# A change to a kernel

A Trainium2 kernel in raw Bass. Each change is traced through the code before it is run; then its result is given, and at the end why.

## The inputs

From the reference program:

~~~python
D_MODEL = 1024
BATCH = 1
SEQ = 512
DEPTH = 2
N_MEM = 256
N_MIXERS = 2
N_GLA = (DEPTH + 1) // 2
N_CONV = DEPTH // 2
GLA_HEADS = 4
GLA_DK = 128
GLA_DV = 256
GLA_QK = GLA_HEADS * GLA_DK
GLA_V = GLA_HEADS * GLA_DV
GLA_GATE_RANK = 16
GLA_GATE_NORM = 16.0
GLA_CHUNK = 64
CONV_CH = D_MODEL
CONV_WIDTH = 31
MEM_HEADS = 4
MEM_DH = 128
MEM_W = MEM_HEADS * MEM_DH
D_FF = 2816
ALPHA = (2 * DEPTH) ** 0.25
BETA = (8 * DEPTH) ** -0.25
LN_EPS = 1e-5
RMS_EPS = 1e-6
GLA_IN = 2 * GLA_QK + 2 * GLA_V + GLA_GATE_RANK + MEM_W
GLA_OUT_IN = GLA_V + MEM_W
CONV_IN = 2 * CONV_CH + MEM_W
CONV_OUT_IN = CONV_CH + MEM_W
kernel_name = "hybrid_gla_conformer_deepnorm_memory"
_drawn_inputs = setup_inputs
def setup_inputs(seed: int = 0) -> dict:
    key = jax.random.key(seed)
    ks = jax.random.split(key, 20)
    nrm = lambda k, shape, s: jax.random.normal(k, shape, jnp.float32) * s
    return {
        "x": nrm(ks[0], (BATCH, SEQ, D_MODEL), 1.0),
        "mem": nrm(ks[1], (BATCH, N_MEM, D_MODEL), 1.0),
        "ln_g": 1.0 + nrm(ks[2], (DEPTH, 3, D_MODEL), 0.01),
        "ln_b": nrm(ks[3], (DEPTH, 3, D_MODEL), 0.01),
        "ffn1_w_gu": nrm(ks[4], (DEPTH, D_MODEL, 2 * D_FF), D_MODEL ** -0.5),
        "ffn1_w_down": nrm(ks[5], (DEPTH, D_FF, D_MODEL), BETA * D_FF ** -0.5),
        "ffn2_w_gu": nrm(ks[6], (DEPTH, D_MODEL, 2 * D_FF), D_MODEL ** -0.5),
        "ffn2_w_down": nrm(ks[7], (DEPTH, D_FF, D_MODEL), BETA * D_FF ** -0.5),
        "mem_w_kv": nrm(ks[8], (DEPTH, D_MODEL, 2 * MEM_W), D_MODEL ** -0.5),
        "gla_w_in": nrm(ks[9], (N_GLA, D_MODEL, GLA_IN), D_MODEL ** -0.5),
        "gla_w_gate2": nrm(ks[10], (N_GLA, GLA_GATE_RANK, GLA_QK), GLA_GATE_RANK ** -0.5),
        "gla_b_gate": nrm(ks[11], (N_GLA, GLA_QK), 0.01),
        "gla_g_onorm": 1.0 + nrm(ks[12], (N_GLA, GLA_DV), 0.01),
        "gla_w_out": nrm(ks[13], (N_GLA, GLA_OUT_IN, D_MODEL), BETA * GLA_OUT_IN ** -0.5),
        "conv_w_in": nrm(ks[14], (N_CONV, D_MODEL, CONV_IN), D_MODEL ** -0.5),
        "conv_w_dw": nrm(ks[15], (N_CONV, CONV_WIDTH, CONV_CH), CONV_WIDTH ** -0.5),
        "conv_b_dw": nrm(ks[16], (N_CONV, CONV_CH), 0.01),
        "conv_ln_g": 1.0 + nrm(ks[17], (N_CONV, CONV_CH), 0.01),
        "conv_ln_b": nrm(ks[18], (N_CONV, CONV_CH), 0.01),
        "conv_w_out": nrm(ks[19], (N_CONV, CONV_OUT_IN, D_MODEL), BETA * CONV_OUT_IN ** -0.5),
    }
def setup_inputs(seed=0):
    import zlib
    import numpy as np
    out = dict(_drawn_inputs(seed))
    spreads = {}
    factors = {'gla_w_gate2': 3.108,
     'gla_b_gate': 24.252,
     'gla_g_onorm': 55.629,
     'conv_b_dw': 8.0,
     'conv_ln_g': 53.668,
     'conv_ln_b': 54.165,
     'mem': 3.328,
     'mem_w_kv': 3.24}
    for name, (base, spread) in spreads.items():
        noise = np.random.default_rng([zlib.crc32(name.encode()), seed]).standard_normal(out[name].shape)
        drawn = base * np.exp(spread * noise) if base else spread * noise
        out[name] = __import__('jax').numpy.asarray(drawn.astype(out[name].dtype))
    for name, factor in factors.items():
        out[name] = (out[name] * factor).astype(out[name].dtype)
    return out
~~~

## The kernel

This version passes the check below. Parts that the changes do not touch are left out, as marked.

~~~python
from contextlib import ExitStack
import concourse.bass as bass
from concourse import mybir
ALU = mybir.AluOpType
ACT = mybir.ActivationFunctionType
F32 = mybir.dt.float32
F32R = mybir.dt.float32r
I32 = mybir.dt.int32
AX_X = mybir.AxisListType.X
P = 128
SEQ = 512
D = 1024
DK = D // P
TB = SEQ // P
# ... lines 15 to 18 left out
HEADS = 4
DKH = 128
CHUNK = 64
NCH = SEQ // CHUNK
RANK = 16
WIDTH = 31
PAD = WIDTH - 1
# ... lines 26 to 31 left out
GLA_SCALE = DKH ** -0.5
# ... lines 33 to 54 left out
GLU_EVAC = [2, 4, 6, 8, 14, 16, 18, 20]
LATE = 3
TAPS_K = [8, 8, 7, 7]
DIAG_PAIR = [3, 5, 7]
PE_TAPS = sum(TAPS_K)
PLAIN = 2
PER_FFN = 2 * FK - 2 * PLAIN
# ... lines 62 to 67 stand in the diff
HALVED = [6, 4, 6, 6, DK, 4, 6]
UNIT = [0, 2, 4, 6, 8, 9, 11]
HALF = SEQ // 2
def before(counts):
    return [sum(counts[:i]) for i in range(len(counts))]
Y_BASE = before(HALVED)
ACC_BASE = before([d - 1 for d in HALVED])
# ... lines 75 to 88 left out
def tokens(ln, h):
    return slice(0, SEQ) if HALVED[ln] == DK else slice(HALF * h, HALF * h + HALF)
def blocks(ln, h):
    return range(TB) if HALVED[ln] == DK else range(2 * h, 2 * h + 2)
# ... lines 93 to 98 left out
def build(nc, a, out):
# ... lines 100 to 102 left out
    with ExitStack() as ctx:
        def sem(name):
            return ctx.enter_context(nc.semaphore(name))
        def views(*specs):
            got = []
            with ExitStack() as part:
                for n, (name, shape, dt) in enumerate(specs):
                    got.append(part.enter_context(nc.sbuf_tensor(name, shape, dt)))
            return got
# ... lines 112 to 121 left out
        exp_last = sb("exp_last", [P, HEADS, NCH])
# ... lines 123 to 125 left out
        ex1_hi, ex1_lo, s12_0 = views(
# ... lines 127 to 131 left out
        diag_tmp, = views(("diag_tmp", [P, 8, 2 * P], F32R))
        early_raw, early_hi, early_lo = views(
# ... lines 134 to 142 left out
        xin, mem_in, mem_hi, mem_lo, kv_t, kv_v, rows_in, dw_in = views(
            ("xin", [P, TB, D], F32), ("mem_in", [P, MB, D], F32),
# ... lines 145 to 147 left out
        h_hi, h_lo = views(("h_hi", [P, FK, SEQ], F32R), ("h_lo", [P, FK, SEQ], F32R))
        ex0_hi, ex0_lo, t_hi, t_lo, hid = views(
            ("ex0_hi", [P, 3, 4, P], F32R), ("ex0_lo", [P, 3, 4, P], F32R),
            ("t_hi", [P, 4, 4, HALF], F32R), ("t_lo", [P, 4, 4, HALF], F32R), ("hid", [P, FK, SEQ], F32))
        *_, s12_1 = views(("h_hi_7", [P, FK, SEQ], F32R), ("h_7", [P, FK - 2, SEQ], F32), ("s12_1", [P, 2, 4, P], F32))
        *_, p5_copy = views(("h_hi_8", [P, FK, SEQ], F32R), ("h_8", [P, FK, SEQ], F32), ("p5_copy", [P, HALF], F32))
        qkv, mo_hi_g, mo_lo_g, qm_g, bk, ke, v_tok = views(
            ("qkv", [P, 16, SEQ], F32), ("mo_hi_g", [P, HEADS, SEQ], F32R), ("mo_lo_g", [P, HEADS, SEQ], F32R),
# ... lines 156 to 162 stand in the diff
        conv_in, _, qm_c, mo_hi_c, mo_lo_c, kv_c, pp_c, c_lo, cin_hi, cin_lo = views(
            ("conv_in", [P, DK, PAD + SEQ], F32), ("align_c", [P, SEQ - DK * PAD % SEQ], F32), ("qm_c", [P, HEADS, SEQ], F32),
            ("mo_hi_c", [P, HEADS, SEQ], F32R), ("mo_lo_c", [P, HEADS, SEQ], F32R),
            ("kv_c", [P, 2048], F32), ("pp_c", [P, 2048], F32), ("c_lo", [P, DK, SEQ], F32R),
            ("cin_hi", [P, 2, PAD + SEQ], F32R), ("cin_lo", [P, 2, PAD + SEQ], F32R))
        _, _, a_spare_c = views(("conv_in2", [P, DK * PAD + SEQ - DK * PAD % SEQ + DK * SEQ], F32), ("mo_qm2", [P, 12 * SEQ], F32),
                                ("a_spare_c", [P, 2, 8, 256], F32R))
        c_hi, = views(("c_hi", [P, DK, SEQ], F32R))
        _, _, b_hi_c, _, b_lo_c = views(("conv_in3", [P, DK, PAD + SEQ], F32), ("align_c3", [P, SEQ - DK * PAD % SEQ], F32),
                                        ("b_hi_c", [P, 8, 256], F32R), ("held_c3", [P, 2 * HEADS * SEQ + 4096 + DK * SEQ], F32R),
                                        ("b_lo_c", [P, 8, 256], F32R))
        out_tok = raw[:, :, :, :].rearrange("p s k n -> p (s k n)").rearrange("p (k b e) -> p k b e", k=DK, b=TB)
# ... lines 175 to 180 left out
        att_mask, reset, exp_a, exp_b, gate_t = usum, qsum, shift, delta, rstd
        att = [att0[:, :, :], sq[0].rearrange("p (b i) -> p b i", b=TB)]
# ... lines 183 to 190 left out
        bank = [ctx.enter_context(nc.psum_tensor(f"bank{i}", [P, SEQ], F32)) for i in range(8)]
        ex_hi, ex_lo, s12 = [ex0_hi, ex1_hi], [ex0_lo, ex1_lo], [s12_0, s12_1]
        s4 = sq[1].rearrange("p (k n) -> p k n", k=4)
        x11, x12 = u[:, 0:4, 0:HALF], u[:, 0:4, HALF:SEQ]
        x21, x22 = u[:, 4:8, 0:HALF], u[:, 4:8, HALF:SEQ]
        T_SUM = [(x11, x12, x11), (x12, x12, x22), (x22, x22, x11), (x21, x21, x22)]
        spare_hi, spare_lo = xhi[:, :, HALF:SEQ], xlo[:, :, HALF:SEQ]
        def a_spare(ln):
            return a_spare_g if ln == LN_GLA_OUT else a_spare_c
        def mean_at(ln):
            return bank[6][:, :] if HALVED[ln] == DK else bank[5][:, HALF:SEQ]
        rows_loaded, first_loaded, consts, gate_w_loaded = (
            sem(n) for n in ("rows_loaded", "first_loaded", "consts", "gate_w_loaded"))
        x_loaded = [sem("x_loaded0"), sem("x_loaded1")]
        mem_loaded = [sem("mem_loaded0"), sem("mem_loaded1")]
        raw_loaded = [sem("raw_loaded0"), sem("raw_loaded1")]
        hi_ready, lo_ready, w_used = sem("hi_ready"), sem("lo_ready"), sem("w_used")
        tr_done, tr_evac = sem("tr_done"), sem("tr_evac")
        mem_hi_ready, mem_ready = sem("mem_hi_ready"), sem("mem_ready")
        kv_evac, kv_stored, kv_loaded, first_hi, first_lo = (
            sem(n) for n in ("kv_evac", "kv_stored", "kv_loaded", "first_hi", "first_lo"))
        silu_done, mul_done, h_hi_done, h_done = (
            sem(n) for n in ("silu_done", "mul_done", "h_hi_done", "h_done"))
        y_even, y_evac, res_done, u0_ready, u_acc, q_acc, sq_done = (
            sem(n) for n in ("y_even", "y_evac", "res_done", "u0_ready", "u_acc", "q_acc", "sq_done"))
        shift_mm, shift_ready, stats_mm, stat_step, var_ready, rs_ready, rstd_diag, mean_mm, rstd_mm = (
            sem(n) for n in ("shift_mm", "shift_ready", "stats_mm", "stat_step", "var_ready",
                             "rs_ready", "rstd_diag", "mean_mm", "rstd_mm"))
        y_half, u_half, sq_half, q_half = (sem(n) for n in ("y_half", "u_half", "sq_half", "q_half"))
        centred, normed, affine_done, x_hi_ready, x_ready = (
            sem(n) for n in ("centred", "normed", "affine_done", "x_hi_ready", "x_ready"))
        gla_evac, z_mm, gate_act, gate_in, gate_chain, exps, prods = (
            sem(n) for n in ("gla_evac", "z_mm", "gate_act", "gate_in", "gate_chain",
                             "exps", "prods"))
        scores_mm, max_done, neg_max_done, p_exp, inv_done, p_norm, pt_mm, pt_evac, mo_mm, mo_hi_done, mo_done = (
            sem(n) for n in ("scores_mm", "max_done", "neg_max_done", "p_exp", "inv_done", "p_norm",
                             "pt_mm", "pt_evac", "mo_mm", "mo_hi_done", "mo_done"))
# ... lines 228 to 233 stand in the diff
                             "y_ready", "y_hi_done", "y_done", "gla_masks"))
        diag_built, diag_stored = sem("diag_built"), sem("diag_stored")
        diag_loaded = [sem("diag_loaded0"), sem("diag_loaded1")]
        early_loaded, early_hi_done, early_done, early_stored = (
            sem(n) for n in ("early_loaded", "early_hi_done", "early_done", "early_stored"))
        conv_lo_loaded = [sem("conv_lo_loaded0"), sem("conv_lo_loaded1")]
        w_sum, ex_hi_ready, ex_lo_ready, part_mm, part_done, t_sum, t_hi_ready, t_ready = (
            sem(n) for n in ("w_sum", "ex_hi_ready", "ex_lo_ready", "part_mm", "part_done", "t_sum", "t_hi_ready", "t_ready"))
        conv_evac, glu_done, taps_done, conv_pad, tap_split, cin_hi_done, cin_done = (
            sem(n) for n in ("conv_evac", "glu_done", "taps_done", "conv_pad", "tap_split",
                             "cin_hi_done", "cin_done"))
        fin_mm, fin_act, fin_dve, out_stored = (sem(n) for n in ("fin_mm", "fin_act", "fin_dve", "out_stored"))
        gain_loaded, fin_rows, rows_centred, b_hi_done = (
            sem(n) for n in ("gain_loaded", "fin_rows", "rows_centred", "b_hi_done"))
        second_loaded, second_hi, second_lo = (sem(n) for n in ("second_loaded", "second_hi", "second_lo"))
        third_hi, third_lo, fin_pool = sem("third_hi"), sem("third_lo"), sem("fin_pool")
        block = ctx.enter_context(nc.Block())
        @block.sync
        def _(sp):
# ... lines 253 to 261 left out
            def ffn(f):
# ... lines 263 to 269 left out
                if f == 0:
                    for i in range(FK // 2):
# ... lines 272 to 277 left out
                        if i - 1 in DIAG_PAIR:
                            diagonal_store(3 + DIAG_PAIR.index(i - 1))
# ... lines 280 to 338 left out
            def load_parameters():
                r0 = 0
                for name, rows in (("ln_g", DEPTH * 3 * DK), ("ln_b", DEPTH * 3 * DK), ("conv_b_dw", DK),
# ... lines 342 to 345 left out
                    sp.dma_start(rows_in[r0:r0 + rows, :], src).then_inc(rows_loaded, 16)
# ... lines 347 to 432 left out
        def _(pool):
# ... lines 434 to 470 left out
            def weight_sums(f, i, s):
# ... lines 472 to 477 left out
                nc.gpsimd.tensor_tensor(s12[s][:, 0], a21, a22, ALU.add).then_inc(w_sum, 1)
                pool.wait_ge(w_sum, 4 * q + 1)
                nc.gpsimd.tensor_tensor(s12[s][:, 1], s12[s][:, 0], a11, ALU.add).then_inc(w_sum, 1)
                nc.gpsimd.tensor_tensor(a21, a21, a11, ALU.add).then_inc(w_sum, 1)
# ... lines 482 to 484 left out
                nc.gpsimd.tensor_tensor(s4, a12, s12[s][:, 1], ALU.add).then_inc(w_sum, 1)
# ... lines 486 to 496 left out
            lo_of(0, range(DK), slice(0, SEQ), xlo, xhi)
# ... lines 498 to 501 left out
            def diagonal(i):
# ... lines 503 to 506 left out
                for t in range(2):
                    last = nc.gpsimd.tensor_tensor(
                        diag_tmp[:, 0:kc, t * P:(t + 1) * P],
                        ident[:, :].rearrange("p (a c) -> p a c", a=1).to_broadcast([P, kc, P]),
                        values[:, sum(TAPS_K[:g]):sum(TAPS_K[:g]) + kc, t:t + 1].to_broadcast([P, kc, P]), ALU.mult)
# ... lines 512 to 515 left out
            for i in range(PLAIN, FK // 2):
                weight_sums(0, i, 0)
                weight_sums(0, i, 1)
                if i in DIAG_PAIR:
                    diagonal(3 + DIAG_PAIR.index(i))
            for d in (6, 7):
                diagonal(d)
            norm(LN_FFN[0])
            nc.gpsimd.memset(att_mask, 1.0).then_inc(gla_masks, 1)
            pool.wait_ge(gla_masks, 1)
# ... lines 526 to 533 stand in the diff
                nc.gpsimd.tensor_tensor(whi[:, s, 0:4, RANK:2 * RANK], raw[:, s, 0:4, 0:RANK],
                                        whi[:, s, 0:4, 0:RANK].bitcast(F32), ALU.subtract).then_inc(lo_ready, 1)
            split_lo(GLA_N + 5, 1, after_dve=True)
            with pool.Fori(1, 5) as i:
                split_lo(GLA_N + 4 + 2 * i, 0)
                split_lo(GLA_N + 5 + 2 * i, 1)
            split_lo_blocks(GLA_N + 14, 0)
# ... lines 541 to 575 left out
            rows = out_tok[:, 0:4, 2, :]
            nc.gpsimd.tensor_tensor(rows, rows, rs[:, 2:3].rearrange("p (a b) -> p a b", a=1).to_broadcast([P, 4, P]),
                                    ALU.mult).then_inc(fin_pool, 1)
            pool.wait_ge(fin_pool, 1)
            nc.gpsimd.tensor_tensor(rows, rows, offset[0].rearrange("p (k e) -> p k e", k=4), ALU.add).then_inc(fin_pool, 1)
        @block.scalar
        def _(act):
            def split_hi(turn, s, kc=8, width=256, late=False, used=None):
# ... lines 584 to 589 left out
                if late:
# ... lines 591 to 760 left out
            def probs_back(m, h):
# ... lines 762 to 766 left out
                nc.scalar.copy(probs_t[:, 0, :], bank[6][:, :]).then_inc(pt_evac, 1)
                if m == 1:
                    act.wait_ge(pt_mm, 2 * g + 2)
                    nc.scalar.copy(probs_t[:, 1, :], bank[7][:, :]).then_inc(pt_evac, 1)
# ... lines 771 to 828 left out
            def gates():
                for h in range(HEADS):
                    act.wait_ge(gate_in, h + 1)
                    nc.scalar.activation(gate_exp[h], bk[:, h, :], ACT.Abs).then_inc(gate_act, 1)
# ... lines 833 to 838 left out
            def decays(h):
                b_h = bk[:, h, :]
# ... lines 841 to 998 left out
        def _(dve):
# ... lines 1000 to 1092 left out
            def add_sum(ln, d):
                dve.wait_ge(y_evac, Y_BASE[ln] + d + 1)
                if isinstance(d, int) and d == 1:
                    dve.wait_ge(u0_ready, ln + 1)
                    nc.vector.tensor_tensor(usum, u[:, 0, :], u[:, 1, :], ALU.add).then_inc(u_acc, 1)
                else:
                    dve.wait_ge(u_acc, ACC_BASE[ln] + d - 1)
                    nc.vector.tensor_tensor(usum, usum, blk(u, d), ALU.add).then_inc(u_acc, 1)
            def add_square(ln, d, t):
                dve.wait_ge(sq_done, Y_BASE[ln] + d + 1)
                if isinstance(d, int) and d == 1:
                    nc.vector.tensor_tensor(qsum, sq[0], sq[1], ALU.add).then_inc(q_acc, 1)
                else:
                    dve.wait_ge(q_acc, ACC_BASE[ln] + d - 1)
                    nc.vector.tensor_tensor(qsum, qsum, sq[t], ALU.add).then_inc(q_acc, 1)
# ... lines 1108 to 1111 left out
            def scaled_x(ln, d):
                res = RES_BASE[ln] + RES_PER * d
                src = xlo[:, :, :].bitcast(F32)
                if d == 0:
                    nc.vector.tensor_scalar(u[:, 0, :], src[:, 0, :], ALPHA, None, ALU.mult).then_inc(res_done, 1)
                else:
                    nc.vector.scalar_tensor_tensor(out=u[:, d, :], in0=src[:, d, :], scalar=ALPHA, in1=shift,
                                                   op0=ALU.mult, op1=ALU.subtract).then_inc(res_done, 1)
                dve.wait_ge(res_done, res + 1)
                nc.vector.scalar_tensor_tensor(out=u[:, d, :], in0=xhi[:, d, :].bitcast(F32), scalar=ALPHA,
                                               in1=u[:, d, :], op0=ALU.mult, op1=ALU.add).then_inc(res_done, 1)
            def residual_pair(ln, p, n_used, coef, banks, between=None, scaled=()):
                for t in range(2):
# ... lines 1125 to 1136 left out
                    nc.vector.scalar_tensor_tensor(out=u[:, d, :], in0=bank[banks[t]][:, :], scalar=coef, in1=u[:, d, :],
                                                   op0=ALU.mult, op1=ALU.add).then_inc(y_evac, 1)
# ... lines 1139 to 1143 left out
            def half_block(ln, h, d, n_used, coef, banks):
# ... lines 1145 to 1155 left out
                nc.vector.scalar_tensor_tensor(out=u[:, d, read], in0=bank[banks[h][d - HALVED[ln]]][:, read], scalar=coef,
                                               in1=u[:, d, read], op0=ALU.mult, op1=ALU.add).then_inc(y_half, 1)
# ... lines 1158 to 1162 left out
                nc.vector.tensor_tensor(usum[:, tok], usum[:, tok], u[:, d, tok], ALU.add).then_inc(u_half, 1)
            def half_square(ln, h, d):
# ... lines 1165 to 1170 left out
                nc.vector.tensor_tensor(qsum[:, tok], qsum[:, tok], sq[d % 2][:, tok], ALU.add).then_inc(q_half, 1)
# ... lines 1172 to 1235 left out
            def statistics(ln, h):
# ... lines 1237 to 1239 left out
                nc.vector.tensor_scalar(mean_sq[:, c0:c0 + 2 * nb], bank[5][:, c0:c0 + 2 * nb], 1.0 / D, None,
                                        ALU.mult).then_inc(stat_step, 1)
                dve.wait_ge(stat_step, 3 * unit + 1)
                nc.vector.tensor_tensor(sq_mean[:, part], mean_sq[:, c0:c0 + nb], mean_sq[:, c0:c0 + nb],
                                        ALU.mult).then_inc(stat_step, 1)
# ... lines 1245 to 1248 left out
                nc.vector.tensor_scalar(var[:, part], var[:, part], 0.0, LN_EPS, ALU.max, ALU.add).then_inc(var_ready, 1)
            def last_rows(ln):
# ... lines 1251 to 1253 left out
                for n in range(4):
                    j, b = divmod(n, 2)
                    dve.wait_ge(fin_rows, n + 1)
                    nc.vector.scalar_tensor_tensor(out=out_tok[:, 4 * j:4 * j + 4, 2 + b, :],
                                                   in0=bank[ROW_BANK[b][j]][:, :].rearrange("p (k e) -> p k e", k=4),
                                                   scalar=mean_sq[:, 4 + b:5 + b], in1=gain[j].rearrange("p (k e) -> p k e", k=4),
                                                   op0=ALU.subtract, op1=ALU.mult).then_inc(rows_centred, 1)
                dve.wait_ge(rs_ready, unit + 1)
                for j, b, k0, kn in LAST_ROWS[1:]:
                    rows = out_tok[:, 4 * j + k0:4 * j + k0 + kn, 2 + b, :]
                    dve.wait_ge(rows_centred, 2 * j + b + 1)
                    nc.vector.scalar_tensor_tensor(out=rows, in0=rows, scalar=rs[:, 2 + b:3 + b],
                                                   in1=offset[j].rearrange("p (k e) -> p k e", k=4)[:, k0:k0 + kn, :],
                                                   op0=ALU.mult, op1=ALU.add).then_inc(fin_dve, 1)
# ... lines 1268 to 1273 left out
            def norm(ln, h):
# ... lines 1275 to 1277 left out
                def centre(k):
                    nc.vector.scalar_tensor_tensor(out=u[:, k, tok], in0=mean_at(ln), scalar=-1.0 / D, in1=u[:, k, tok],
                                                   op0=ALU.mult, op1=ALU.add).then_inc(centred, 1)
                def scale(k):
                    dve.wait_ge(centred, DK * unit + k + 1)
                    nc.vector.tensor_tensor(u[:, k, tok], u[:, k, tok], bank[7][:, tok], ALU.mult).then_inc(normed, 1)
# ... lines 1284 to 1289 left out
                nc.vector.tensor_tensor(
                    diag_rstd[:, tok].rearrange("p (b c) -> p b c", b=n),
                    ident[:, :].rearrange("p (a c) -> p a c", a=1).to_broadcast([P, n, P]),
                    rs[:, part].rearrange("p (b a) -> p b a", a=1).to_broadcast([P, n, P]), ALU.mult).then_inc(rstd_diag, 1)
# ... lines 1294 to 1312 left out
            def maxima(m, h):
# ... lines 1314 to 1320 left out
                nc.vector.tensor_scalar(neg_max, row_max, -MEM_SCALE, None, ALU.mult).then_inc(neg_max_done, 1)
# ... lines 1322 to 1327 left out
            def normalise(m, h):
# ... lines 1329 to 1332 left out
                for b in range(TB):
                    nc.vector.tensor_scalar(probs[:, b, :], probs[:, b, :], inv_sum[:, b:b + 1], None,
                                            ALU.mult).then_inc(p_norm, 1)
            def probs_back(m, h):
# ... lines 1337 to 1341 left out
                nc.vector.tensor_copy(probs_t[:, 1, :], bank[7][:, :]).then_inc(pt_evac, 1)
# ... lines 1343 to 1379 left out
            nc.vector.memset(reset[:, 0:SEQ:CHUNK], 0.0).then_inc(gate_chain, 1)
            def gates():
                for h in range(HEADS):
                    dve.wait_ge(z_mm, h + 1)
                    nc.vector.tensor_scalar(bk[:, h, :], bank[Z_BANK[h]][:, :], prm[:, ROW_GATE + h:ROW_GATE + h + 1], None,
                                            ALU.add).then_inc(gate_in, 1)
                for h in range(HEADS):
                    dve.wait_ge(gate_in, h + 1)
                    dve.wait_ge(gate_act, 2 * HEADS + h + 1)
                    nc.vector.scalar_tensor_tensor(out=gate_exp[h], in0=bk[:, h, :], scalar=0.0, in1=gate_exp[h],
                                                   op0=ALU.min, op1=ALU.subtract).then_inc(gate_chain, 1)
                    dve.wait_ge(gate_chain, 2 * h + 2)
# ... lines 1392 to 1411 stand in the diff
            nc.vector.tensor_copy(a_t, bank[4][0:2 * RANK, :]).then_inc(gla_evac, 1)
            split_lo(GLA_N + 4, 0)
            gates()
            for t in range(2):
                nc.vector.memset(att[t], 0.0).then_inc(att_clear, 1)
            for h in range(HEADS):
# ... lines 1418 to 1420 left out
                    decayed(1)
                elif h == 3:
                    decayed(3)
                probs_back(0, h)
                if h == 1:
                    decayed(0)
# ... lines 1427 to 1454 stand in the diff
                dve.wait_ge(o_read, 4 * h + 4)
                nc.vector.tensor_tensor(ke[:, h, :], exp_a, exp_b, ALU.add).then_inc(ss_done, 1)
            dve.wait_ge(rms_mm, 1)
            nc.vector.tensor_scalar(rms_v, bank[4][:, 0:16], 1.0 / 256, RMS_EPS, ALU.mult, ALU.add).then_inc(rms_var, 1)
            dve.wait_ge(rms_rs, 1)
            for h in range(HEADS):
                nc.vector.tensor_tensor(
                    ke[:, h, :].rearrange("p (b c) -> p b c", b=TB),
                    ident[:, :].rearrange("p (a c) -> p a c", a=1).to_broadcast([P, TB, P]),
                    rms_r[:, TB * h:TB * h + TB].rearrange("p (b a) -> p b a", a=1).to_broadcast([P, TB, P]),
                    ALU.mult).then_inc(rms_diag, 1)
            for h in range(HEADS):
                dve.wait_ge(rms_bcast, h + 1)
                for k in (2 * h, 2 * h + 1):
                    g = ROW_ONORM + k % 2
                    nc.vector.scalar_tensor_tensor(out=u[:, k, :], in0=u[:, k, :], scalar=prm[:, g:g + 1],
                                                   in1=bank[4 + h][:, :], op0=ALU.mult, op1=ALU.mult).then_inc(y_scaled, 1)
                for k in (2 * h, 2 * h + 1):
                    dve.wait_ge(y_scaled, k + 1)
                    dve.wait_ge(gla_evac, 21 + k + 1)
                    nc.vector.tensor_tensor(u[:, k, :], u[:, k, :], r_act(k), ALU.mult).then_inc(y_ready, 1)
# ... lines 1476 to 1486 left out
            def glu(n):
                dve.wait_ge(conv_evac, GLU_EVAC[n])
                row = conv_in[:, GLU_BLOCK[n], PAD:PAD + SEQ]
                nc.vector.tensor_tensor(row, row, act_out[n % 2], ALU.mult).then_inc(glu_done, 1)
# ... lines 1491 to 1497 left out
            def taps(i, between, lag=0):
                at = {}
                for pos in range(WIDTH + lag):
                    for t, j in ((0, pos), (1, pos - lag)):
# ... lines 1502 to 1506 left out
                        if j == 0:
                            dve.wait_ge(glu_done, GLU_BLOCK.index(c) + 1)
                        if j == 0 and i < 2:
                            nc.vector.tensor_scalar(u[:, c, :], src, w, prm[:, ROW_BDW + c:ROW_BDW + c + 1],
                                                    ALU.mult, ALU.add).then_inc(taps_done, 1)
                        else:
# ... lines 1513 to 1516 left out
                            nc.vector.scalar_tensor_tensor(out=u[:, c, :], in0=src, scalar=w, in1=u[:, c, :],
                                                           op0=ALU.mult, op1=ALU.add).then_inc(taps_done, 1)
# ... lines 1519 to 1530 left out
            def last_taps():
                for t in range(2):
                    d = PE_C + t
                    dve.wait_ge(tap_init, 2 + t + 1)
                    for j in range(PE_TAPS, WIDTH):
                        if j > PE_TAPS:
                            dve.wait_ge(taps_done, 6 * WIDTH + (WIDTH - PE_TAPS) * t + j - PE_TAPS)
                        nc.vector.scalar_tensor_tensor(out=u[:, d, :], in0=conv_in[:, d, j:j + SEQ],
                                                       scalar=w_dw[:, d * WIDTH + j:d * WIDTH + j + 1], in1=u[:, d, :],
                                                       op0=ALU.mult, op1=ALU.add).then_inc(taps_done, 1)
            def pe_blocks():
                dve.wait_ge(w_used, DIAG_N + len(TAPS_K))
                for t in range(2):
                    d = PE_C + t
                    dve.wait_ge(taps_done, 6 * WIDTH + (WIDTH - PE_TAPS) * (t + 1))
                    nc.vector.tensor_tensor(u[:, d, :], u[:, d, :], bank[2 + t][:, :], ALU.add).then_inc(y_evac, 1)
# ... lines 1547 to 1585 left out
        def _(pe):
# ... lines 1587 to 1593 left out
            def mm3_half(h, to, w_hi, w_lo, k, t, hi, lo, k_in, start, stop):
# ... lines 1595 to 1597 left out
                return nc.tensor.matmul(to[:, tok], w_lo[:, k, w], hi[:, k_in, tok], start=False, stop=stop,
                                        skip_group_check=True)
# ... lines 1600 to 1630 left out
            def sums(ln, h, spread=True):
# ... lines 1632 to 1636 left out
                if spread:
                    nc.tensor.matmul(mean_at(ln), ones[:, :], usum[:, tok], start=True, stop=True,
                                     skip_group_check=True).then_inc(mean_mm, 1)
                for j, x in enumerate((usum, qsum)):
# ... lines 1641 to 1644 left out
                    for b in bs:
                        c = 2 * bs[0] + len(bs) * j + b - bs[0]
                        last = nc.tensor.matmul(bank[5][:, c:c + 1], x[:, b * P:(b + 1) * P], ones[:, 0:1],
                                                start=(HALVED[ln] == DK and c == 0), stop=(j == 1 and b == bs[-1]),
                                                skip_group_check=True)
                last.then_inc(stats_mm, 1)
            def spread_rstd(ln, h):
                tok = tokens(ln, h)
                pe.wait_ge(rstd_diag, UNIT[ln] + h + 1)
                nc.tensor.matmul(bank[7][:, tok], ones[:, :], diag_rstd[:, tok], start=True, stop=True,
                                 skip_group_check=True).then_inc(rstd_mm, 1)
# ... lines 1656 to 1707 left out
            def seven_products(f, i, g):
# ... lines 1709 to 1720 left out
                early, late = slice(0, HALF), slice(HALF, SEQ)
                pe.wait_ge(mul_done if g else silu_done, gated_by(f, i))
                pe.wait_ge(lo_ready, FFN_N[f] + 2 * i + g + 1)
                product(r1, *weight(top, left), *x(top, early), True).then_inc(part_mm, 1)
# ... lines 1725 to 1869 left out
            def transposes(m, h):
# ... lines 1871 to 1873 left out
                if g:
                    pe.wait_ge(pt_evac, 2 * g)
# ... lines 1876 to 1881 left out
            def outputs(m, h):
# ... lines 1883 to 1885 left out
                pe.wait_ge(pt_evac, 2 * g + 2)
# ... lines 1887 to 1926 left out
            for n in range(8):
# ... lines 1928 to 1945 left out
                else:
                    for j in range(MB):
                        to, rows = bank[2 * (n % 2) + j][:, 0:256], slice(j * P, (j + 1) * P)
# ... lines 1949 to 1974 left out
            def values(j):
                pe.wait_ge(lo_ready, n0 + 4 + j + 1)
                for b in range(TB):
                    to = bank[2 * (j % 2) + b // 2][:, (b % 2) * 256:(b % 2) * 256 + 256]
                    tok = slice(b * P, (b + 1) * P)
                    for k in range(DK):
                        nc.tensor.matmul(to, xhi[:, k, tok], whi[:, j % 2, k, :], start=(k == 0), stop=False, skip_group_check=True)
                        nc.tensor.matmul(to, xhi[:, k, tok], wlo[:, j % 2, k, :], start=False, stop=False, skip_group_check=True)
                        last = nc.tensor.matmul(to, xlo[:, k, tok], whi[:, j % 2, k, :], start=False, stop=(k == DK - 1),
                                                skip_group_check=True)
                last.then_inc(w_used, 1)
            def gates_of_r(first, count):
                for i in range(first, first + count):
                    j, k = divmod(i, DK)
                    if k == 0:
                        pe.wait_ge(lo_ready, n0 + 12 + j + 1)
                        if j < 3:
                            pe.wait_ge(gla_evac, 21 + 2 * j)
                        else:
                            pe.wait_ge(o_read, 16)
                    for t in range(2):
                        last = mm3(bank[R_BANK[j][t]][:, :], j % 2, k, t, xhi[:, k, :], xlo[:, k, :], k == 0, k == DK - 1)
                    if k == DK - 1:
                        last.then_inc(w_used, 1)
            def low_rank():
                for s in range(2):
                    pe.wait_ge(lo_ready, n0 + 2 + s + 1)
                    for k in range(4):
# ... lines 2003 to 2005 left out
                        for part in ((both, low) if first else (low, both)):
                            w, x, to = part
                            last = nc.tensor.matmul(to, w, x, start=(first and part is both),
                                                    stop=(s == 1 and k == 3 and part is both), skip_group_check=True)
# ... lines 2010 to 2012 left out
            for _ in range(4):
# ... lines 2014 to 2032 left out
            transposes(0, 2)
            qkv_chunk(6)
            outputs(0, 2)
            scores(0, 3)
            qkv_chunk(7)
            transposes(0, 3)
# ... lines 2039 to 2063 stand in the diff
            outputs(0, 3)
            gates_of_r(2, 2)
# ... lines 2066 to 2078 stand in the diff
                        pe.wait_ge(o_read, 4 * (h - 1) + 2 * e + 2)
                    cols = slice(h * 256 + e * P, h * 256 + (e + 1) * P)
# ... lines 2081 to 2092 stand in the diff
                pe.wait_ge(ss_done, h + 1)
                for b in range(TB):
                    last = nc.tensor.matmul(bank[4][:, TB * h + b:TB * h + b + 1], ke[:, h, b * P:(b + 1) * P],
                                            ones[:, 0:1], start=True, stop=True)
            last.then_inc(rms_mm, 1)
            for h in range(HEADS):
                if h % 2 == 0:
                    gates_of_r(24 + 2 * h, 4)
                pe.wait_ge(rms_diag, h + 1)
                nc.tensor.matmul(bank[4 + h][:, :], ones[:, :], ke[:, h, :], start=True, stop=True).then_inc(rms_bcast, 1)
# ... lines 2103 to 2169 left out
            def rows(ks):
# ... lines 2171 to 2218 left out
~~~

## The check

Each version is built for the chip and then run in the instruction-level simulator with its race detector on. The run must end, and the outputs must be finite and agree with the reference within bounds. A version can fail by a data race, a semaphore race, a deadlock, NaN or inf, wrong values, a read of memory that it has not written, or a refusal by the build. The simulator fills memory that was never written with NaN and refuses most reads of bytes that still belong to an earlier tile. The race detector takes semaphore waits and drains, with what follows from them, as order. Queue order serves between TensorE's matmuls and transposes, except in the row-tile case below; on another engine it does not order a compute instruction's write after an earlier compute instruction's read, whatever the distance. It also counts as data races, when nothing orders them, two engines on one PSUM bank and 32-partition quadrant, reads included; two matmuls from different row tiles of one tiling mode into one bank and quadrant; and two Pool instructions in which different Q7 cores both read or both write the same 16 partitions, the cores being counted from each operand's start partition. A wait on an engine's compute instruction covers its earlier compute instructions. Most reads of SBUF or PSUM bytes last written under another tensor's name are refused, padding included.

## Change 1, to the kernel above

~~~diff
--- before.py
+++ after.py
@@ -62,6 +62,8 @@
 SUMMED = FK - 2 * PLAIN
 KEPT = 6
 UP_BANKS = [(2, 3), (6, 7)]
+DECAYED = [0, 1, 2, 3]
+STATE_BANK = [(6, 0), (7, 0), (7, 256)]
 LN_FFN = [0, 2, 3, 6]
 LN_GLA_OUT, LN_CONV, LN_CONV_OUT = 1, 4, 5
 LN_ROW = {0: 0, 1: 1, 2: 2, 3: 3, 5: 4, 6: 5}
@@ -156,7 +158,11 @@
             ("qm_g", [P, HEADS, SEQ], F32), ("bk", [P, HEADS, SEQ], F32), ("ke", [P, HEADS, SEQ], F32),
             ("v_tok", [P, TB, D], F32))
         _, states, att0 = views(
-            ("q_k", [P, 8, SEQ], F32), ("states", [P, 2, 7, 256], F32), ("att0", [P, TB, P], F32))
+            ("q_k", [P, 8, SEQ], F32), ("states", [P, 2, TB - 1, 256], F32), ("att0", [P, TB, P], F32))
+        _, q_odd = views(("q_k2", [P, 8 * SEQ + 2 * (TB - 1) * 256 + TB * P], F32), ("q_odd", [P, HEADS, TB, CHUNK], F32))
+        _, last_sum, exp_block = views(
+            ("q_k3", [P, 8 * SEQ + 2 * (TB - 1) * 256 + TB * P + HEADS * TB * CHUNK], F32),
+            ("last_sum", [P, HEADS, NCH], F32), ("exp_block", [P, HEADS, TB], F32))
         a_spare_g, r_late, _, y_lo, y_hi = views(
             ("a_spare_g", [P, 2, 8, 256], F32R), ("r_late", [P, 8, SEQ], F32), ("mo_qm", [P, 12, SEQ], F32),
             ("y_lo", [P, 8, SEQ], F32R), ("y_hi", [P, 8, SEQ], F32R))
@@ -228,6 +234,7 @@
         kdt_mm, kdt_evac, att_mm, att_evac, ds_mm, state_done, o_mm, o_read, ss_done = (
             sem(n) for n in ("kdt_mm", "kdt_evac", "att_mm", "att_evac", "ds_mm", "state_done",
                              "o_mm", "o_read", "ss_done"))
+        lasts, q_local, q_block = sem("lasts"), sem("q_local"), sem("q_block")
         reset_done, att_clear, tap_init = sem("reset_done"), sem("att_clear"), sem("tap_init")
         rms_mm, rms_var, rms_rs, rms_diag, rms_bcast, y_scaled, y_ready, y_hi_done, y_done, gla_masks = (
             sem(n) for n in ("rms_mm", "rms_var", "rms_rs", "rms_diag", "rms_bcast", "y_scaled",
@@ -526,8 +533,6 @@
             m = att_mask.rearrange("p (b i) -> p b i", b=TB)
             nc.gpsimd.affine_select(out=m, in_=m, compare_op=ALU.is_ge, fill=0.0, base=0,
                                     pattern=[[0, TB], [1, P]], channel_multiplier=-1).then_inc(gla_masks, 1)
-            pool.wait_ge(gla_masks, 2)
-            nc.gpsimd.memset(m[0:CHUNK, :, CHUNK:P], 0.0).then_inc(gla_masks, 1)
             for s in range(2):
                 pool.wait_ge(hi_ready, GLA_N + 2 + s + 1)
                 pool.wait_ge(lo_ready, GLA_N + 2 + s)
@@ -1392,20 +1397,36 @@
                     nc.vector.tensor_tensor_scan(bk[:, h, :], reset, gate_exp[h], 0.0, ALU.mult, ALU.add).then_inc(gate_chain, 1)
                 dve.wait_ge(gate_chain, 2 * HEADS + 1)
             def decayed(h):
+                h_at = DECAYED.index(h)
                 dve.wait_ge(gate_chain, 2 * HEADS + 1)
                 if h == 0:
                     dve.wait_ge(gla_evac, 5 + 8)
                 else:
                     dve.wait_ge(exps, 4 * h)
                 b_h = bk[:, h, :].rearrange("p (c s) -> p c s", s=CHUNK)
+                last = bk[:, h, CHUNK - 1:SEQ:CHUNK]
+                nc.vector.tensor_copy(last_sum[:, h, 1:NCH:2], last[:, 1:NCH:2]).then_inc(lasts, 1)
+                nc.vector.tensor_tensor(last_sum[:, h, 0:NCH:2], last[:, 0:NCH:2], last[:, 1:NCH:2], ALU.add).then_inc(lasts, 1)
+                dve.wait_ge(lasts, 2 * h_at + 2)
                 nc.vector.tensor_tensor(gate_t.rearrange("p (c s) -> p c s", s=CHUNK),
-                                        b_h[:, :, CHUNK - 1:CHUNK].to_broadcast([P, NCH, CHUNK]), b_h,
+                                        last_sum[:, h, :].rearrange("p (c a) -> p c a", a=1).to_broadcast([P, NCH, CHUNK]), b_h,
                                         ALU.subtract).then_inc(prods, 1)
+                q = qkv[:, h, :].rearrange("p (b c s) -> p b c s", c=2, s=CHUNK)
+                grown = exp_a.rearrange("p (b c s) -> p b c s", c=2, s=CHUNK)
                 dve.wait_ge(exps, 4 * h + 1)
-                nc.vector.scalar_tensor_tensor(out=qkv[:, h, :], in0=qkv[:, h, :], scalar=GLA_SCALE, in1=exp_a,
+                nc.vector.scalar_tensor_tensor(out=q_odd[:, h, :, :], in0=q[:, :, 1, :], scalar=GLA_SCALE, in1=grown[:, :, 1, :],
+                                               op0=ALU.mult, op1=ALU.mult).then_inc(q_local, 1)
+                nc.vector.scalar_tensor_tensor(out=q[:, :, 0, :], in0=q[:, :, 0, :], scalar=GLA_SCALE, in1=grown[:, :, 0, :],
                                                op0=ALU.mult, op1=ALU.mult).then_inc(prods, 1)
                 dve.wait_ge(exps, 4 * h + 2)
                 nc.vector.tensor_tensor(ke[:, h, :], qkv[:, 4 + h, :], exp_b, ALU.mult).then_inc(prods, 1)
+                dve.wait_ge(exps, 4 * h + 3)
+                dve.wait_ge(q_local, h_at + 1)
+                nc.vector.tensor_tensor(q[:, :, 1, :], q_odd[:, h, :, :],
+                                        exp_last[:, h, 0:NCH:2].rearrange("p (b a) -> p b a", a=1).to_broadcast([P, TB, CHUNK]),
+                                        ALU.mult).then_inc(q_block, 1)
+                nc.vector.tensor_tensor(exp_block[:, h, :], exp_last[:, h, 0:NCH:2], exp_last[:, h, 1:NCH:2],
+                                        ALU.mult).then_inc(q_block, 1)
                 dve.wait_ge(exps, 4 * h + 4)
                 nc.vector.tensor_tensor(qkv[:, 4 + h, :], qkv[:, 4 + h, :], exp_a, ALU.mult).then_inc(prods, 1)
             dve.wait_ge(w_used, GLA_N + 4)
@@ -1427,28 +1448,34 @@
                 elif h == 2:
                     decayed(2)
                 mo_lo_part(0, h)
-            dve.wait_ge(gla_masks, 3)
+            dve.wait_ge(gla_masks, 2)
             dve.wait_ge(att_clear, 2)
             def mask_att(h):
                 dve.wait_ge(att_mm, h + 1)
                 if h >= 2:
                     dve.wait_ge(o_mm, 2 * (h - 1))
-                nc.vector.copy_predicated(att[h % 2], att_mask.rearrange("p (b i) -> p b i", b=TB).bitcast(I32),
-                                          bank[5][:, :].rearrange("p (b i) -> p b i", b=TB)).then_inc(att_evac, 1)
+                early, late = slice(0, CHUNK), slice(CHUNK, P)
+                mask = att_mask.rearrange("p (b i) -> p b i", b=TB).bitcast(I32)
+                nc.vector.copy_predicated(att[h % 2][early, :, :], mask[early, :, :],
+                                          bank[5][early, :].rearrange("p (b i) -> p b i", b=TB)).then_inc(att_evac, 1)
+                nc.vector.copy_predicated(att[h % 2][late, :, late], mask[late, :, late],
+                                          bank[6][late, HALF:SEQ].rearrange("p (b i) -> p b i", b=TB)).then_inc(att_evac, 1)
             mask_att(0)
             for h in range(HEADS):
                 s_h = states[:, h % 2, :, :]
-                for c in range(7):
-                    dve.wait_ge(ds_mm, 2 * h + c // 4 + 1)
-                    if h >= 2 and c == 0:
-                        dve.wait_ge(o_mm, 2 * (h - 1))
-                    add = bank[6 + c % 2][:, (c // 2 % 2) * 256:(c // 2 % 2) * 256 + 256]
-                    if c == 0:
+                dve.wait_ge(ds_mm, h + 1)
+                if h >= 2:
+                    dve.wait_ge(o_mm, 2 * (h - 1))
+                if h == 0:
+                    dve.wait_ge(q_block, 2 * HEADS)
+                for b in range(TB - 1):
+                    add = bank[STATE_BANK[b][0]][:, STATE_BANK[b][1]:STATE_BANK[b][1] + 256]
+                    if b == 0:
                         nc.vector.tensor_copy(s_h[:, 0, :], add).then_inc(state_done, 1)
                     else:
-                        dve.wait_ge(state_done, 7 * h + c)
-                        nc.vector.scalar_tensor_tensor(out=s_h[:, c, :], in0=s_h[:, c - 1, :],
-                                                       scalar=exp_last[:, h, c:c + 1], in1=add,
+                        dve.wait_ge(state_done, (TB - 1) * h + b)
+                        nc.vector.scalar_tensor_tensor(out=s_h[:, b, :], in0=s_h[:, b - 1, :],
+                                                       scalar=exp_block[:, h, b:b + 1], in1=add,
                                                        op0=ALU.mult, op1=ALU.add).then_inc(state_done, 1)
                 if h + 1 < HEADS:
                     mask_att(h + 1)
@@ -2039,25 +2066,32 @@
             pe.wait_ge(p_exp, 16)
             def keys_and_att(h):
                 pe.wait_ge(prods, 4 * h + 4)
+                pe.wait_ge(q_block, 2 * h + 2)
                 if h:
                     pe.wait_ge(kdt_evac, h)
                 for b in range(TB):
                     last = nc.tensor.transpose(bank[4][:, b * P:(b + 1) * P], qkv[:, 4 + h, b * P:(b + 1) * P], ident[:, :])
                 last.then_inc(kdt_mm, 1)
                 if h:
-                    pe.wait_ge(att_evac, h)
+                    pe.wait_ge(att_evac, 2 * h)
                 for b in range(TB):
                     tok = slice(b * P, (b + 1) * P)
-                    last = nc.tensor.matmul(bank[5][:, tok], ke[:, h, tok], qkv[:, h, tok], start=True, stop=True)
+                    nc.tensor.matmul(bank[5][:, tok], ke[:, h, tok], qkv[:, h, tok], start=True, stop=True)
+                if h:
+                    pe.wait_ge(state_done, (TB - 1) * (h - 1) + 1)
+                else:
+                    pe.wait_ge(pt_evac, 2 * HEADS)
+                for b in range(TB):
+                    last = nc.tensor.matmul(bank[6][:, HALF + b * CHUNK:HALF + (b + 1) * CHUNK], ke[:, h, b * P:(b + 1) * P],
+                                            q_odd[:, h, b, :], start=True, stop=True)
                 last.then_inc(att_mm, 1)
-            def state_sums(h, chunks):
-                if h or chunks[0]:
-                    pe.wait_ge(state_done, 7 * h + chunks[0])
-                for c in chunks:
-                    rows = slice(64 * (c % 2), 64 * (c % 2) + 64)
-                    last = nc.tensor.matmul(bank[6 + c % 2][:, (c // 2 % 2) * 256:(c // 2 % 2) * 256 + 256],
-                                            bk[rows, h, (c // 2) * P:(c // 2 + 1) * P],
-                                            v_tok[rows, c // 2, h * 256:(h + 1) * 256], start=True, stop=True)
+            def state_sums(h):
+                if h:
+                    pe.wait_ge(state_done, (TB - 1) * h)
+                pe.wait_ge(att_evac, 2 * h + 2)
+                for b in range(TB - 1):
+                    last = nc.tensor.matmul(bank[STATE_BANK[b][0]][:, STATE_BANK[b][1]:STATE_BANK[b][1] + 256], bk[:, h, b * P:(b + 1) * P],
+                                            v_tok[:, b, h * 256:(h + 1) * 256], start=True, stop=True)
                 last.then_inc(ds_mm, 1)
             keys_and_att(0)
             gates_of_r(0, 2)
@@ -2066,13 +2100,11 @@
             pe.wait_ge(mo_done, 4)
             for h in range(HEADS):
                 pe.wait_ge(kdt_evac, h + 1)
-                state_sums(h, range(4))
+                state_sums(h)
+                gates_of_r(4 + 4 * h, 2)
                 if h + 1 < HEADS:
                     keys_and_att(h + 1)
-                gates_of_r(4 + 4 * h, 2)
-                state_sums(h, range(4, 7))
                 gates_of_r(6 + 4 * h, 2)
-                pe.wait_ge(att_evac, h + 1)
                 for e in range(2):
                     to = bank[e]
                     if h:
@@ -2081,12 +2113,12 @@
                     for b in range(TB):
                         nc.tensor.matmul(to[:, b * P:(b + 1) * P], v_tok[:, b, cols], att[h % 2][:, b, :],
                                          start=(b == 0), stop=False, skip_group_check=True)
-                    for c in range(1, NCH):
+                    for b in range(1, TB):
                         if e == 0:
-                            pe.wait_ge(state_done, 7 * h + c)
-                        tok = slice(c * CHUNK, (c + 1) * CHUNK)
-                        last = nc.tensor.matmul(to[:, tok], states[:, h % 2, c - 1, e * P:(e + 1) * P], qkv[:, h, tok],
-                                                start=False, stop=(c == NCH - 1), skip_group_check=True)
+                            pe.wait_ge(state_done, (TB - 1) * h + b)
+                        tok = slice(b * P, (b + 1) * P)
+                        last = nc.tensor.matmul(to[:, tok], states[:, h % 2, b - 1, e * P:(e + 1) * P], qkv[:, h, tok],
+                                                start=False, stop=(b == TB - 1), skip_group_check=True)
                     last.then_inc(o_mm, 1)
             gates_of_r(20, 4)
             for h in range(HEADS):
~~~

### Trace

1. The hunks, in order.
 - Constants `DECAYED` and `STATE_BANK` (banks 6 and 7).
 - `states` shrinks to [P,2,3,256], `att0` moves, and `q_odd`, `last_sum`, `exp_block` are new.
 - New semaphores `lasts`, `q_local`, `q_block`.
 - Pool's third mask step goes, and `gla_masks` ends at 2.
 - `decayed` builds sums to the end of a 128-token block, a local odd q and a block q.
 - `mask_att` becomes two predicated copies, from banks 5 and 6. The state loop has 3 steps.
 - PE: the second score product goes to bank 6, columns 256:512. There is one `state_sums` per head, and the output product runs by block.

2. Layout, in words. `q_k` is 0..4096, `states` 4096..5632, `att0` 5632..6144. The padding `q_k2` is 4096+1536+512 = 6144, so `q_odd` is 6144..7168. `q_k3` is 7168, so `last_sum` is 7168..7200 and `exp_block` ends at 7216. The old group ended at 4096+3584+512 = 8192, so nothing grows. `q` and `k` are blocks 0..7 of `qkv`, below 4096. `r_late` spans 4096..8192. Could it be written while `q_odd` lives? The old `states` and `att0` filled that whole span through the head loop, so an early write there would already have destroyed them. `r_act`'s lines are left out. The last PE read of `q_odd` is in `keys_and_att(3)`, before `gates_of_r(20, 4)`.

3. Algebra. `bk` is a prefix sum over 64 tokens, restarted by `reset`. `last_sum` is last_even+last_odd for an even chunk and last_odd for an odd one. Minus b, this is the decay to the block's end. `q_odd` holds q·scale·exp(b), and `q[:, :, 1]` becomes that times exp(last_even), the decay from the block's start. `ke` is k·exp(-b) per chunk.
 - Even key, even query: direct, bank 5.
 - Even key, odd query: exp(b_q+last_even-b_k), bank 5.
 - Odd key, odd query: exp(b_q-b_k), bank 6.
 - Odd key, even query: never copied, zero from the memset.

 All four cases are right.

4. Mask. After `memset` 1.0 and `affine_select` with i-p >= 0, the mask is causal over 128. The removed memset blanked early keys for late queries, which are now wanted. Early copy: 64 partitions, [4,128] on each operand. Late copy: partitions 64..127, `att` [4,64], mask [4,64], bank 6 256 columns as [4,64]. All start at partition 64, and VectorE may read PSUM. The one PSUM input and fp32 output into SBUF are legal. `gla_masks` 2 is the last count, and the wait is on it.

5. Order of `decayed`. The calls visible are `decayed(1)` then `decayed(3)` before `probs_back`, and `decayed(0)` at h==1, `decayed(2)` at h==2 after it. The condition over `decayed(1)` is left out, but the wait `exps, 4 * h` fits 0,1,2,3, which is `DECAYED`. Counts: `lasts` 2,4,6,8 against `2*h_at+2`; `q_local` 1..4 against `h_at+1`; `q_block` 2,4,6,8 against PE's `2*h+2`.

6. Hazards on DVE. Does rewriting `q[:, :, 1]` race the earlier read of it? `dve.wait_ge(q_local, h_at + 1)` orders it. `last_sum` is read after `lasts`. `exp_a` is read by the `q_odd` operation and overwritten by ACT for the fourth exponential; the `prods` increment at 4h+2 comes after on DVE, and a wait on it covers the earlier read. `exp_last` is read after `exps` 4h+3. The ACT lines are left out, so whether the third increment is `exp_last`, and whether it covers column 7, cannot be seen; its shape is the full NCH, and the first two and the fourth counts have their tensors already.

7. Bank 6, head 0. PE waits `pt_evac` 8, i.e. ACT's and DVE's two copies for four heads, before writing columns 256:512. Can it hang? `transposes(0, 3)` precedes it on PE, and `outputs(0, 2)` too, so DVE reaches `probs_back(0, 3)`. The `kdt_mm` increment is issued ahead of the wait. `outputs(0, 3)` comes later on PE; its bank is left out. Had it been bank 6, it would overwrite scores; nothing printed shows that.

8. Bank 6, later heads. `keys_and_att(1)` waits `att_evac` 2 (both copies of head 0) and `state_done` 1 (the b=0 copy out of bank 6). For h=3: `att_evac` 6, `state_done` 7. DVE's steps b=1,2 read bank 7 while PE writes bank 6, so no collision. `state_sums(h)` waits `state_done` 3h and `att_evac` 2h+2, so the left half of bank 6 is not written while `mask_att(h)` reads the right. The Trainium skill's PSUM page says `first_mm` clears bits over the bank, not data; every product here is a single start=True matmul, so earlier halves keep their values.

9. Deadlock walk.
 - PE h=0: `state_sums(0)` needs `att_evac` 2, from `mask_att(0)`, which needs `att_mm` 1, already issued.
 - DVE then takes `ds_mm` 1 and `q_block` 8, makes `state_done` 1..3; PE's `keys_and_att(1)` passes at 1 and gives `att_mm` 2. DVE's `mask_att(1)` gives `att_evac` 4.
 - PE h=2: `state_sums(2)` needs `att_evac` 6; `mask_att(2)` needs `o_mm` 2, from head 0's outputs, earlier on PE.
 - h=3: `mask_att(3)` needs `o_mm` 4, given before iteration 2 ends. State steps for h=3 need `o_mm` 4 and `ds_mm` 4.

 No cycle.

10. The output for b=1..3 uses states[b-1] with block q, waiting `state_done` 3h+b at e=0. The e=1 pass follows on the same queue. The removed `att_evac, h + 1` wait before the outputs is covered by the stronger one in `state_sums`. Slot reuse h%2 is held by `o_mm` 2(h-1) for both `att` and `states`.

11. Numbers. exp(-b) still ranges over 64 tokens, so its growth is unchanged; the new factors are decays of at most 1. Exponentials of the block sum may underflow to 0, harmlessly.

12. Weighing. The riskiest access is the bank 6 right half, in a bank shared with state sums and memory transposes. It is closed by `pt_evac` 8, `state_done` 3(h-1)+1 and `att_evac` 2h+2. Remaining doubt lies only in omitted lines: the bank of `outputs` and the order inside `decays`. No printed line gives a fault, so the forecast is a pass.

Verdict before the run: it passes the check (chance of passing: 82 in 100).

### Result

The version passed the check. It also gave the right result on a Trainium2 chip.

## Why change 1 passed

A near version failed with a data race:

~~~text
PsumBankConflict: PSUM bank conflict (core 0): DVE READ(bank7) and the earlier PE WRITE(bank7) both use PSUM bank 7, partitions 0-31, and nothing orders them: the earlier instruction is PE instruction #3643 and engine DVE is only synchronized with PE instructions through #3631.
Prior Instruction I-9247 :  PE Matmult out=[dt.float32@bank7_set+448:[[512, 128], [1, 64]]] in=[dt.float32@q_odd_set+192:[[1024, 128], [1, 64]], dt.float32@ke_set+384:[[2048, 128], [1, 128]]] start_tensor_calc=True stop_tensor_calc=True tile_size=(128, 128) tile_position=(0, 0)  update:S[att_mm]++1
[cut]
~~~

From that version to this one (the hunks that bear on the fault; 2 others are left out):

~~~diff
--- before.py
+++ after.py
@@ -64,4 +64,5 @@
 UP_BANKS = [(2, 3), (6, 7)]
 DECAYED = [0, 1, 2, 3]
+STATE_BANK = [(6, 0), (7, 0), (7, 256)]
 LN_FFN = [0, 2, 3, 6]
 LN_GLA_OUT, LN_CONV, LN_CONV_OUT = 1, 4, 5
@@ -1459,5 +1460,5 @@
                                           bank[5][early, :].rearrange("p (b i) -> p b i", b=TB)).then_inc(att_evac, 1)
                 nc.vector.copy_predicated(att[h % 2][late, :, late], mask[late, :, late],
-                                          bank[7][late, HALF:SEQ].rearrange("p (b i) -> p b i", b=TB)).then_inc(att_evac, 1)
+                                          bank[6][late, HALF:SEQ].rearrange("p (b i) -> p b i", b=TB)).then_inc(att_evac, 1)
             mask_att(0)
             for h in range(HEADS):
@@ -2078,7 +2079,9 @@
                     nc.tensor.matmul(bank[5][:, tok], ke[:, h, tok], qkv[:, h, tok], start=True, stop=True)
                 if h:
-                    pe.wait_ge(state_done, (TB - 1) * h)
+                    pe.wait_ge(state_done, (TB - 1) * (h - 1) + 1)
+                else:
+                    pe.wait_ge(pt_evac, 2 * HEADS)
                 for b in range(TB):
-                    last = nc.tensor.matmul(bank[7][:, HALF + b * CHUNK:HALF + (b + 1) * CHUNK], ke[:, h, b * P:(b + 1) * P],
+                    last = nc.tensor.matmul(bank[6][:, HALF + b * CHUNK:HALF + (b + 1) * CHUNK], ke[:, h, b * P:(b + 1) * P],
                                             q_odd[:, h, b, :], start=True, stop=True)
                 last.then_inc(att_mm, 1)
~~~

The weakest place is the first write of the odd-key scores for head 0. They go into columns 256:512 of a bank that the memory attention still uses: bank 6 is copied by ACT, `nc.scalar.copy(probs_t[:, 0, :], bank[6][:, :])`, and bank 7 by DVE, `nc.vector.tensor_copy(probs_t[:, 1, :], bank[7][:, :])`. The line `pe.wait_ge(pt_evac, 2 * HEADS)` asks for 8, two copies for each of four heads, so PE writes after both.

The near version waited only under `if h:` and wrote bank 7. Its message names the write at `bank7_set+448` from `q_odd_set+192` and `ke_set+384`: head 0, b = 3. From #3631 to #3643 are 12 PE instructions, the four transposes and eight products of `keys_and_att(0)`. The DVE read is therefore likely the `probs_back(0, 3)` copy, synchronised only through the transposes ahead of them. The message does not print that instruction.

For later heads `state_done` at 3(h-1)+1 suffices, because `STATE_BANK` leaves only b = 0 in bank 6; `att_evac` 2h covers the previous masked reads. The deciding rule, two engines on one bank and quadrant need an order, is in the message and the Trainium skill's page on PSUM.

The trace in hindsight. The forecast was right. Step 7 decided it for head 0 and step 8 for heads 1 to 3; the near version's message shows the conflict that the `pt_evac` wait of step 7 excludes, there on bank 7. Recounted: the layout ends at 7216, `att_evac` is 6 and `state_done` 7 before head 3's scores, and `o_mm` 4 is given before `mask_att(3)` is needed. Step 2 rested on left-out lines for `r_act`, step 6 for `decays`, and step 7 for the bank of `outputs(0, 3)`. The pass settles those doubts for the checker, and the chip run gave the right result.

To carry over. When a new product is put into a PSUM bank that an earlier phase also used, check the first trip separately: a wait under `if h:` orders only the later trips, and another engine's last read from the earlier phase must be ordered before the first trip's write too.
